# A change to a kernel

A Trainium2 kernel in raw Bass. Each change is traced through the code before it is run; then its result is given, and at the end why.

## The inputs

From the reference program:

~~~python
D_MODEL = 1024
BATCH = 1
SEQ = 256
DEPTH = 2
DEC_BATCH = 8
DEC_SEQ = 4
PAST_LEN = 2048
PAGE_SIZE = 128
D_MIX = D_MODEL
D_A = D_MIX // 4
D_B = D_MIX // 4
D_C = D_MIX // 4
D_D = D_MIX - D_A - D_B - D_C
CONV_A_W = 31
CONV_C_W = 3
CHUNK = 128
N_HEADS_B = 4
HD_B = D_B // N_HEADS_B
POOL_WINDOWS = (2, 4, 8, 16)
N_POOL_GROUPS = 4
POOL_GC = D_D // N_POOL_GROUPS
POOL_PAST = 15
D_IN = 2 * D_A + 2 * D_B + 3 * D_C + D_D
SPLIT_POINTS = (D_A, 2 * D_A, 2 * D_A + D_B, 2 * D_A + 2 * D_B, 2 * D_A + 2 * D_B + D_C,
                2 * D_A + 2 * D_B + 2 * D_C, 2 * D_A + 2 * D_B + 3 * D_C)
D_FF = (7 * D_MODEL) // 2
N_EXPERTS = 8
TOP_K = 2
MOE_BLOCK = 128
N_DENSE = (DEPTH + 1) // 2
N_MOE = DEPTH // 2
ALPHA = (2.0 * DEPTH) ** 0.25
BETA = (8.0 * DEPTH) ** -0.25
LN_EPS = 1e-5
kernel_name = "hymba_conv_gmlp_pool_deepnorm_decode"
~~~

The reference program's inputs, by name, type and shape:

~~~text
x_prompt: float32 [1, 256, 1024]
x_sample: float32 [8, 4, 1024]
state_conv_a: float32 [2, 8, 30, 256]
state_conv_c: float32 [2, 8, 2, 256]
state_pool_d: float32 [2, 8, 15, 256]
ln_in_g: float32 [1024]
ln_in_b: float32 [1024]
w_in: float32 [2, 1024, 2048]
conv_a_w: float32 [2, 31, 256]
conv_a_b: float32 [2, 256]
ln_a_g: float32 [2, 256]
ln_a_b: float32 [2, 256]
ln_v_g: float32 [2, 256]
ln_v_b: float32 [2, 256]
w_s: float32 [2, 4, 128, 128]
b_s: float32 [2, 4, 128]
conv_c_w: float32 [2, 3, 256]
w_pool: float32 [2, 4, 64, 64]
pool_scale: float32 [2, 256]
w_out: float32 [2, 1024, 1024]
ln_mix_g: float32 [2, 1024]
ln_mix_b: float32 [2, 1024]
w_ff_gate: float32 [1, 1024, 3584]
w_ff_up: float32 [1, 1024, 3584]
w_ff_down: float32 [1, 3584, 1024]
w_router: float32 [1, 1024, 8]
w_e_gate: float32 [1, 8, 1024, 3584]
w_e_up: float32 [1, 8, 1024, 3584]
w_e_down: float32 [1, 8, 3584, 1024]
ln_ffn_g: float32 [2, 1024]
ln_ffn_b: float32 [2, 1024]
~~~

## The kernel

This version passes the check below. Parts that the changes do not touch are left out, as marked.

~~~python
from contextlib import ExitStack
import numpy as np
import concourse.bass as bass
from concourse import mybir
ALU = mybir.AluOpType
ACT = mybir.ActivationFunctionType
AX_X = mybir.AxisListType.X
F32 = mybir.dt.float32
F32R = mybir.dt.float32r
I32 = mybir.dt.int32
U32 = mybir.dt.uint32
P = 128
DEPTH, D_MODEL, SEQ, DEC_BATCH, DEC_SEQ = 2, 1024, 256, 8, 4
N_SAMPLE = DEC_BATCH * DEC_SEQ
TOKENS = SEQ + N_SAMPLE
KB = D_MODEL // P
# ... lines 17 to 20 left out
D_FF, N_EXPERTS = 3584, 8
# ... lines 22 to 24 left out
TT = 3
TC = TOKENS + 2
XW = 304
TILE_ROWS = [P, P, TOKENS - 2 * P]
SLOTS = 6
SPLIT = 3
FPC = 2
CH = KB * FPC * P
GROUPS = FB // FPC
GC = 512
# ... lines 35 to 40 stand in the diff
LEVELS = (TOKENS - 1) // W
CAND = LEVELS * N_EXPERTS
N_ITEMS = N_EXPERTS + MAX_EXTRA + 1
PAIRS = N_EXPERTS // 2
# ... lines 45 to 56 left out
Z_BLOCKS = [2, 3, 0, 1, 6, 7, 4, 5, 14, 15, 12, 13, 8, 9, 10, 11]
# ... lines 58 to 68 left out
    at = 2 * KB + layer * VEC_LAYER
# ... lines 70 to 75 left out
    at = 0
# ... lines 77 to 81 left out
def build(nc, t_in, t_out):
    ctx = ExitStack()
    with ctx:
        def sb(name, shape, dt=F32):
            return ctx.enter_context(nc.sbuf_tensor(name, shape, dt))
        def sem(name):
            return ctx.enter_context(nc.semaphore(name))
# ... lines 89 to 100 left out
        ext_at = (nc.sbuf_base + 31) // 32 * 32
# ... lines 102 to 104 left out
        assert ext_at + 2 * 4 * KB * W <= nc.sbuf_base
        work_at = (nc.sbuf_base + 31) // 32 * 32
        work = sb("work", [P, FB * TOKENS])
        assert nc.sbuf_base == work_at + 4 * FB * TOKENS
# ... lines 109 to 111 left out
        odd_at = nc.sbuf_base + (P - nc.sbuf_base) % 512
        ws_t = sb("ws_t", [P, DEPTH, HEADS, CHUNK])
        ws_s = sb("ws_s", [N_SAMPLE, DEPTH, HEADS, N_SAMPLE])
# ... lines 115 to 122 stand in the diff
        w_router = sb("w_router", [P, KB, N_EXPERTS])
        rstd_at = (nc.sbuf_base + 31) // 32 * 32
        rstd_bc = sb("rstd_bc", [P, TC])
        assert nc.sbuf_base == rstd_at + 4 * TC
        scat = nc.alloc_sbuf_tensor_at("scat0", [P, TOKENS], F32R, offset=rstd_at)
        var_tok = sb("var_tok", [P, TT])
        rstd_tok = sb("rstd_tok", [P, TT])
        minus_half = sb("minus_half", [P, TT])
# ... lines 131 to 137 stand in the diff
            v = buf[:, at:at + n]
            if len(dims) == 2:
# ... lines 140 to 143 left out
        at = 0
        acc_a_w, at = part(work, at, MB, TC)
        sig_w, at = part(work, at, MB, TC)
        gv_w, at = part(work, at, MB, TC)
        gu_w, at = part(work, at, MB, TC)
        cc_w, at = part(work, at, MB, TC)
        acc_a, sig, gv, gu, cc = (v[:, :, 0:TOKENS] for v in (acc_a_w, sig_w, gv_w, gu_w, cc_w))
        vn, at = part(work, at, MB, TOKENS)
        sq_s, at = part(work, at, MB, TOKENS)
        acc_c, at = part(work, at, MB, LEN_C)
        sum_a, at = part(work, at, MB, LEN_D)
        sum_b, at = part(work, at, MB, LEN_D)
        v_tok, at = part(work, at, TT, MB * P)
# ... lines 157 to 176 left out
        at = 0
        gate_e, at = part(work, at, 2, GC)
        sel_w, _ = part(bs[:, :, :, :].rearrange("p l b t -> p (l b t)"), 0, TT, W)
        def over_work(name, shape):
# ... lines 181 to 183 left out
            assert at <= FB * TOKENS
            return t
        h_tok_hi = over_work("h_tok_hi", [P, TT, D_MODEL])
        h_tok_lo = over_work("h_tok_lo", [P, TT, D_MODEL])
        sel = over_work("sel", [P, TT, 2 * W])
        at = 0
        def slots_of(x):
            flat = x[:, :, :].rearrange("p k t -> p (k t)")
            return flat[:, 0:2 * KB * W].rearrange("p (e k n) -> p e k n", e=2, k=KB)
        xs_hi, xs_lo = slots_of(x_hi), slots_of(x_lo)
# ... lines 194 to 199 stand in the diff
        a_hi = [v[:, 0:GB * W].rearrange("p (f n) -> p f n", f=GB) for v in (ad_hi, odd_hi)]
        a_lo = [v[:, 0:GB * W].rearrange("p (f n) -> p f n", f=GB) for v in (ad_lo, odd_lo)]
# ... lines 202 to 205 left out
        slot_gate, at = part(ybuf, at, 2)
        item_pos, at = part(ybuf, at, TT, N_ITEMS)
        item_gate, at = part(ybuf, at, TT, N_ITEMS)
        logit, at = part(ybuf, at, TT, N_EXPERTS)
        logit_t, at = part(ybuf, at, TOKENS)
        key, at = part(ybuf, at, TT, N_EXPERTS)
        hot1, at = part(ybuf, at, TT, N_EXPERTS)
        hot2, at = part(ybuf, at, TT, N_EXPERTS)
        chosen, at = part(ybuf, at, TT, N_EXPERTS)
        cand_pos, at = part(ybuf, at, TT, CAND)
        cand_gate, at = part(ybuf, at, TT, CAND)
        col, at = part(ybuf, at, 8, TT)
        counts, at = part(ybuf, at, N_EXPERTS)
        is_extra, at = part(ybuf, at, CAND)
        extra_rank, at = part(ybuf, at, CAND)
        picked, at = part(ybuf, at, MAX_EXTRA, CAND)
        tmp, at = part(ybuf, at, max(MAX_EXTRA, CAND) * CAND)
        tab_f, at = part(ybuf, at, 1 + MAX_EXTRA)
        assert at <= KB * TOKENS
        def const(name, dims=None):
            a, n = cst_at(name)
            v = cst[:, a:a + n]
            return v.rearrange("p (a b) -> p a b", a=dims) if dims else v
        ident = const("ident")
        before = const("before")
# ... lines 231 to 257 left out
        logits_ready, logits_out, logits_turned = sem("logits_ready"), sem("logits_out"), sem("logits_turned")
        h_turned, h_tok_hi_done, h_tok_lo_done = sem("h_turned"), sem("h_tok_hi_done"), sem("h_tok_lo_done")
# ... lines 260 to 265 stand in the diff
        table_ready, chosen_top = sem("table_ready"), sem("chosen_top")
        chunk_done = sem("chunk_done")
# ... lines 268 to 271 left out
        sel_ready, sel_w_ready, gathered = sem("sel_ready"), sem("sel_w_ready"), sem("gathered")
        x_hi_done, x_lo_done = sem("x_hi_done"), sem("x_lo_done")
        sel_turned, scat_ready = sem("sel_turned"), sem("scat_ready")
        e_silu, e_act, a_turned = sem("e_silu"), sem("e_act"), sem("a_turned")
        a_hi_done, a_lo_done = sem("a_hi_done"), sem("a_lo_done")
        y_lo_done, y_hi_done, scattered, added = (sem("y_lo_done"), sem("y_hi_done"), sem("scattered"),
                                            sem("added"))
# ... lines 279 to 288 left out
        for layer in range(DEPTH):
            for j, c in enumerate(Z_CHUNKS):
                stream.append((t_in["w_in"][layer, 0, c], z_ready, 16 * layer + FPC * (j + 1)))
            for j, c in enumerate(OUT_CHUNKS):
                whole.append(len(stream))
                done = (w_out_done, 3 * layer + j + 1) if j < 3 else (proj_ready, KB * (proj_uses + 1))
                stream.append((t_in["w_out"][layer, c, 0], *done))
            proj_uses += 1
            if layer == 0:
# ... lines 298 to 300 left out
                for g in range(GROUPS):
                    done = (down_chunk, FPC * (g + 1)) if g < GROUPS - 1 else (proj_ready, 8 * proj_uses + 8)
# ... lines 303 to 339 left out
        def _(sp):
# ... lines 341 to 370 left out
            n_items = sp.value_load(table[0:1, 0:1], min_val=N_EXPERTS, max_val=N_EXPERTS + MAX_EXTRA)
# ... lines 372 to 376 left out
            y_out = t_out["y_t"].rearrange("(k p) t -> p k t", p=P)
            for q in range(4):
                sp.wait_ge(ln_out, OUT_AT["ffn1"] + 2 * (q + 1))
                sp.dma_start(y_out[:, 2 * q:2 * q + 2, :], h[:, 2 * q:2 * q + 2, :]).then_inc(st_y, 16)
            sp.wait_ge(st_y, 64)
        @block.tensor
        def _(pe):
# ... lines 384 to 431 left out
            def w_parts(out, c, at, hi, lo, first, last):
                slot = cut_no(c) % SPLIT
# ... lines 434 to 437 left out
            def z_first_chunk(c0, i, norm=None):
                c = c0 + i
                slot = cut_no(c) % SPLIT
# ... lines 441 to 482 left out
            def z_block(layer, n, c0):
                if layer == 0 and n == 4:
                    c = c0 + n // FPC
                    slot, at = cut_no(c) % SPLIT, Z_BLOCKS[n] % FPC * P
# ... lines 487 to 593 left out
            def dense(c0, norm):
                first = [(which, f) for which in range(2) for f in range(FPC)]
                pe.wait_ge(lo_done, cut_no(c0) + 2)
                pe.wait_ge(bias_lo, DEFERRED.index("mix0") + 1)
                for k in range(KB):
# ... lines 599 to 601 left out
                    for which, f in first:
                        last = w_parts(bank[2 * f + which][:, 0:TC], c0 + which, k * FPC * P + f * P,
                                       x_hi[:, k, 0:TC], x_lo[:, k, 0:TC], k == 0, k == KB - 1)
                        if k == KB - 1:
                            last.then_inc(up_ready if which else gate_ready, 1)
# ... lines 607 to 691 left out
            def gather_pair(p, q, first=False):
# ... lines 693 to 701 left out
                last.then_inc(gathered, 1)
# ... lines 703 to 710 left out
            def turn_pair(p, q):
                pe.wait_ge(x_rows_in, 32 * p)
# ... lines 713 to 716 left out
                last.then_inc(gathered, 1)
            def gather_one(n, half):
                pe.wait_ge(sel_ready, PAIRS + n - N_EXPERTS + 1)
# ... lines 720 to 725 left out
                last.then_inc(gathered, 1)
            def parts(out, hi, lo, w_at, columns, first, last):
                slot = (CUT0 + w_at) % SPLIT
                for n, (x, w) in enumerate(((hi, w_hi), (hi, w_lo), (lo, w_hi))):
                    ins = mm(out, x, w[slot][:, columns], start=(first and n == 0), stop=(last and n == 2),
# ... lines 731 to 736 left out
            for q in range(4):
                if q >= 2:
# ... lines 739 to 750 stand in the diff
                        pe.wait_ge(lo_done, i * CPI + CUT0 + p + 1)
                        for k in range(KB // 2):
                            kk = half * (KB // 2) + k
                            last = parts(out, xs_hi[:, e, kk, :], xs_lo[:, e, kk, :], p, slice(k * GC, (k + 1) * GC),
                                         kk == 0, kk == KB - 1)
                        last.then_inc(chunk_done, 1)
                def turn(g):
                    pe.wait_ge(e_act, i * E_GROUPS + g + 1)
                    for f in range(GB):
                        last = nc.tensor.transpose(bank[6][:, f * W:(f + 1) * W], gate_e[:, g % 2, f * P:(f + 1) * P],
                                                   ident)
                    last.then_inc(a_turned, 1)
                def down(g, half):
# ... lines 764 to 766 left out
                    for f in range(GB // 2):
                        ff = half * (GB // 2) + f
                        for d in range(2):
                            at = f * D_MODEL + d * 512
                            last = parts(bank[4 + d][:, :], a_hi[g % 2][:, ff, :], a_lo[g % 2][:, ff, :], p,
# ... lines 772 to 784 stand in the diff
                        pe.wait_ge(e_act, i * E_GROUPS + g - 1)
# ... lines 786 to 791 stand in the diff
                    if g == E_GROUPS - 1:
                        turn(g)
                    down(g - 1, 1)
                if after == "pair":
                    turn_pair(x_next, 0)
                    turn_pair(x_next, 1)
                if after == "one":
                    gather_one(i + 1, 0)
                down(E_GROUPS - 1, 0)
                if after == "pair":
                    for q in (2, 3):
# ... lines 803 to 826 stand in the diff
                    out = bank[SCATTER_BANKS[d]][:, 0:TOKENS]
                    for q in of:
                        mm(out, y_hi[q][:, d, :], scat[q][:, :], start=(q == of[0]), stop=False)
# ... lines 830 to 842 stand in the diff
        def _(act):
            A = nc.scalar.activation
# ... lines 845 to 847 left out
            def ln_squares(name, x, sq):
                for b in range(LN_BLOCKS[name]):
                    act.wait_ge(ln_xc, LN_AT[name] + b + 1)
                    A(sq[:, b, :], x[:, b, :], ACT.Square).then_inc(ln_sq, 1)
# ... lines 852 to 865 left out
            def cut(c):
# ... lines 867 to 874 left out
                A(w_hi[n % SPLIT][:, :], ring[c % SLOTS][:, :], ACT.Copy).then_inc(hi_done, 1)
            def bias_parts(bias):
                A(x_hi[:, :, TOKENS:TOKENS + 1], vec[:, bias:bias + KB].unsqueeze(2), ACT.Copy).then_inc(bias_hi, 1)
            def scaled_hi(name, x, g, first=0, last=KB):
                for b in range(first, last):
                    act.wait_ge(ln_xc, LN_AT[name] + b + 1)
                    A(x_hi[:, b, 0:TOKENS], x[:, b, :], ACT.Copy, scale=vec[:, g + b:g + b + 1]).then_inc(in_hi_done, 1)
# ... lines 882 to 886 left out
            def mixer(layer, c0):
# ... lines 888 to 935 left out
                A(v_tok[:, 0:2, :], bank[6][:, :].rearrange("p (t n) -> p t n", t=2), ACT.Copy).then_inc(v_tok_act, 1)
                act.wait_ge(v_turned, 2 * layer + 2)
                A(v_tok[0:N_SAMPLE, 2, :], bank[7][0:N_SAMPLE, 0:MB * P], ACT.Copy).then_inc(v_tok_act, 1)
# ... lines 939 to 972 left out
            def hidden_hi(f):
# ... lines 974 to 976 left out
                A(ad_hi[:, f % 2 * TOKENS:(f % 2 + 1) * TOKENS], act_d[:, f, :], ACT.Copy).then_inc(act_hi_done, 1)
# ... lines 978 to 1007 left out
            for n, (t, half) in enumerate(TURNS):
# ... lines 1009 to 1012 left out
                A(h_tok_hi[0:rows, t, half * 512:(half + 1) * 512], bank[2 + 2 * t + half][0:rows, :],
                  ACT.Copy).then_inc(h_tok_hi_done, 1)
            act.wait_ge(route, 5)
            A(col[:, 2, :], col[:, 2, :], ACT.Exp).then_inc(exp_done, 1)
            def pair_hi(p, q):
                act.wait_ge(gathered, 4 * p + q + 1)
                A(xs_hi[:, :, 2 * q:2 * q + 2, :], bank[2 + q % 2][:, :].rearrange("p (k e n) -> p e k n", k=2, e=2),
                  ACT.Copy).then_inc(x_hi_done, 1)
            def tokens_hi(n, half):
                act.wait_ge(gathered, 4 * PAIRS + 2 * (n - N_EXPERTS) + half + 1)
                A(xs_hi[:, 1, 4 * half:4 * half + 4, :], bank[2 + half][:, :].rearrange("p (k n) -> p k n", k=4),
                  ACT.Copy).then_inc(x_hi_done, 1)
            for q in range(4):
# ... lines 1026 to 1032 stand in the diff
                            act.wait_ge(chunk_done, i * CPI + SPLIT + item_place["gate", g, 1] + 1)
                            if g >= 2:
                                act.wait_ge(a_turned, i * E_GROUPS + g - 1)
                            A(gate_e[:, g % 2, :], bank[2 * (g % 2)][:, :], ACT.Silu).then_inc(e_silu, 1)
                        if kind == "parts":
                            act.wait_ge(a_turned, i * E_GROUPS + g + 1)
                            A(a_hi[g % 2], bank[6][:, :].rearrange("p (f n) -> p f n", f=GB),
                              ACT.Copy).then_inc(a_hi_done, 1)
                    if CUT_AHEAD <= p < CPI:
                        item_arrived(act, i, p)
                        act.wait_ge(chunk_done, i * CPI + p + 1)
                        A(w_hi[(CUT0 + p) % SPLIT][:, :], ring[(START + p) % SLOTS][:, :], ACT.Copy).then_inc(hi_done, 1)
                if after == "pair":
                    pair_hi(x_next, 0)
                    pair_hi(x_next, 1)
                if after == "one":
                    tokens_hi(i + 1, 0)
                def cut_next():
                    for p in range(CUT_AHEAD):
                        item_arrived(act, i + 1, p)
                        act.wait_ge(chunk_done, i * CPI + CPI + p + 1)
                        A(w_hi[(CUT0 + p) % SPLIT][:, :], ring[(START + p) % SLOTS][:, :], ACT.Copy).then_inc(hi_done, 1)
                if n_items is None:
                    cut_next()
# ... lines 1057 to 1077 stand in the diff
            with act.Fori(N_EXPERTS - 1, n_items) as i:
                item(i, 1, "one", None, n_items)
            large_ln("ffn1", r, vec_at("ln_ffn_g", 1), vec_at("ln_ffn_b", 1))
        @block.vector
        def _(dve):
# ... lines 1083 to 1094 left out
            def cut(c):
                n = cut_no(c)
                dve.wait_ge(hi_done, n + 1)
                V.tensor_tensor(w_lo[n % SPLIT][:, :], ring[c % SLOTS][:, :], w_hi[n % SPLIT][:, :].bitcast(F32),
                                ALU.subtract).then_inc(lo_done, 1)
            def bias_parts(bias):
                n = DEFERRED_BIAS.index(bias)
                dve.wait_ge(bias_hi, n + 1)
                V.tensor_tensor(x_lo[:, :, TOKENS:TOKENS + 1], vec[:, bias:bias + KB].unsqueeze(2),
                                x_hi[:, :, TOKENS:TOKENS + 1].bitcast(F32), ALU.subtract).then_inc(bias_lo, 1)
            def scaled_lo(name, x, g, b):
                dve.wait_ge(in_hi_done, in_cuts(name) + b + 1)
                V.scalar_tensor_tensor(out=x_lo[:, b, 0:TOKENS], in0=x[:, b, :], scalar=vec[:, g + b:g + b + 1],
                                       in1=x_hi[:, b, 0:TOKENS].bitcast(F32), op0=ALU.mult,
                                       op1=ALU.subtract).then_inc(in_lo_done, 1)
# ... lines 1110 to 1161 left out
            def mixer(layer, c0):
# ... lines 1163 to 1192 left out
                def sample_sums():
                    for b in range(MB):
                        dve.wait_ge(prods, MB * layer + b + 1)
                        V.tensor_reduce(sample_cols(acc_a[:, b, :]), prod_s[layer][b], AX_X, ALU.add).then_inc(summed_s, 1)
# ... lines 1197 to 1426 left out
            def step(ins):
                steps[0] += 1
                ins.then_inc(route, 1)
                dve.wait_ge(route, steps[0])
            def over_experts(v):
                return v.unsqueeze(2).broadcast_to([P, TT, N_EXPERTS])
            rank8 = const("rank8").unsqueeze(1).broadcast_to([P, TT, N_EXPERTS])
# ... lines 1434 to 1449 left out
            def top(values, hot, best):
                V.tensor_reduce(best, values, AX_X, ALU.max).then_inc(chosen_top, 1)
# ... lines 1452 to 1469 left out
            V.tensor_tensor(chosen[:, :, :], chosen[:, :, :], valid, ALU.mult).then_inc(chosen_ready, 1)
            step(V.tensor_tensor(col[:, 2, :], col[:, 1, :], col[:, 0, :], ALU.subtract))
            dve.wait_ge(pad_ready, 3)
            def tokens_low(*turns):
                for n in turns:
# ... lines 1475 to 1477 left out
                    V.tensor_tensor(h_tok_lo[0:rows, t, at], bank[2 + 2 * t + half][0:rows, :],
                                    h_tok_hi[0:rows, t, at].bitcast(F32), ALU.subtract).then_inc(h_tok_lo_done, 1)
# ... lines 1480 to 1482 left out
            item_p = item_pos[:, :, 0:N_EXPERTS]
# ... lines 1484 to 1490 left out
                        last = V.tensor_scalar(sel[0:rows, t, e * W:(e + 1) * W], const("slot")[0:rows, :],
                                               item_pos[0:rows, t, column], None, ALU.is_equal)
# ... lines 1493 to 1505 left out
            def extra_items():
# ... lines 1507 to 1527 left out
                step(V.tensor_tensor(square, const("earlier", CAND),
                                     is_extra[:, :].unsqueeze(1).broadcast_to([P, CAND, CAND]), ALU.mult))
# ... lines 1530 to 1538 left out
                for src, dst in ((cand_pos, item_pos), (cand_gate, item_gate)):
# ... lines 1540 to 1547 left out
                    yield
                prod = tmp[:, 0:MAX_EXTRA * CAND].rearrange("p (a b) -> p a b", a=MAX_EXTRA)
                step(V.tensor_tensor(prod, picked[:, :, :],
                                     const("cand_expert").unsqueeze(1).broadcast_to([P, MAX_EXTRA, CAND]), ALU.mult))
                yield
                step(V.tensor_reduce(tab_f[:, 1:1 + MAX_EXTRA], prod, AX_X, ALU.add))
                yield
                step(V.tensor_reduce(tab_f[:, 0:1], is_extra[:, :], AX_X, ALU.add))
                yield
# ... lines 1557 to 1562 stand in the diff
                                bank[2 + q % 2][:, :].rearrange("p (k e n) -> p e k n", k=2, e=2),
                                xs_hi[:, :, 2 * q:2 * q + 2, :].bitcast(F32), ALU.subtract).then_inc(x_lo_done, 1)
            def tokens_lo(n, half):
                dve.wait_ge(x_hi_done, 4 * PAIRS + 2 * (n - N_EXPERTS) + half + 1)
                V.tensor_tensor(xs_lo[:, 1, 4 * half:4 * half + 4, :],
                                bank[2 + half][:, :].rearrange("p (k n) -> p k n", k=4),
# ... lines 1569 to 1581 stand in the diff
                            dve.wait_ge(e_silu, i * E_GROUPS + g + 1)
# ... lines 1583 to 1589 stand in the diff
                            if g == 1 and after == "pair":
                                select(bass.ds(2 * x_next, 1), bass.ds(2 * x_next + 1, 1))
                            if g == 3 and after == "pair":
                                dve.wait_ge(row_sums, x_next)
                                V.tensor_scalar(slot_row[:, :], bank[7][:, 300:304:2], float(TOKENS), None,
                                                ALU.add).then_inc(slot_row_ready, 1)
                            if g == 3 and after == "one":
                                select(bass.ds(i + 1, 1))
                        if kind == "parts":
                            dve.wait_ge(a_hi_done, i * E_GROUPS + g + 1)
                            V.tensor_tensor(a_lo[g % 2], bank[6][:, :].rearrange("p (f n) -> p f n", f=GB),
                                            a_hi[g % 2].bitcast(F32), ALU.subtract).then_inc(a_lo_done, 1)
                    if CUT_AHEAD <= p < CPI:
                        dve.wait_ge(hi_done, i * CPI + CUT0 + p + 1)
                        V.tensor_tensor(w_lo[(CUT0 + p) % SPLIT][:, :], ring[(START + p) % SLOTS][:, :],
                                        w_hi[(CUT0 + p) % SPLIT][:, :].bitcast(F32), ALU.subtract).then_inc(lo_done, 1)
# ... lines 1606 to 1609 left out
                if after == "one":
                    tokens_lo(i + 1, 0)
                def cut_next():
                    for p in range(CUT_AHEAD):
                        dve.wait_ge(hi_done, i * CPI + CPI + CUT0 + p + 1)
                        V.tensor_tensor(w_lo[(CUT0 + p) % SPLIT][:, :], ring[(START + p) % SLOTS][:, :],
                                        w_hi[(CUT0 + p) % SPLIT][:, :].bitcast(F32), ALU.subtract).then_inc(lo_done, 1)
                if n_items is None:
                    cut_next()
# ... lines 1619 to 1624 stand in the diff
                                           in0=bank[4 + half][:, :].rearrange("p (k n) -> p k n", k=4),
# ... lines 1626 to 1634 stand in the diff
                    return
                dve.wait_ge(r_start, KB)
                for d in range(KB):
                    dve.wait_ge(scattered, n_scat * KB + d + 1)
                    V.tensor_tensor(r[:, d, :], r[:, d, :], bank[SCATTER_BANKS[d]][:, 0:TOKENS],
                                    ALU.add).then_inc(added, 1)
                if after == "one":
# ... lines 1642 to 1659 stand in the diff
        @block.gpsimd
        def _(pool):
            G = nc.gpsimd
            def layer_norm_root(name):
                n = LNS.index(name)
                pool.wait_ge(ln_ve, n + 1)
                G.tensor_tensor(rstd_tok[:, :], var_tok[:, :], minus_half[:, :], ALU.pow).then_inc(ln_rs, 1)
            G.memset(w_pool[:, :, :, :], 0.0).then_inc(pool_set, 1)
            pool.wait_ge(pool_set, 1)
            def load_past(layer):
                for ext, past, src, done in ((ext_a, PAST_A, "past_a", past_a), (ext_c, PAST_C, "past_c", past_c),
                                             (ext_d, POOL_PAST, "past_d", past_d)):
                    for b in range(MB):
                        v = samples_of(ext, b, past, 0, past)
                        s = t_in[src][layer, b * P:(b + 1) * P]
                        for half in range(2):
                            lo = 4 * half
                            G.dma_start(v[:, lo:lo + 4, :], s[:, lo:lo + 4, :]).then_inc(done, 16)
# ... lines 1678 to 1697 left out
            def store_rows(layer, ext, past, name, done):
                for b in range(MB):
                    G.dma_start(t_out[name + "_p"][layer, b * P:(b + 1) * P], ext[:, b, SEQ:SEQ + past]).then_inc(done, 16)
                    G.dma_start(t_out[name + "_s"][layer, b * P:(b + 1) * P],
                                samples_of(ext, b, past, DEC_SEQ, DEC_SEQ + past)).then_inc(done, 16)
            for layer in range(DEPTH):
# ... lines 1704 to 1711 left out
                for b in range(MB):
                    G.dma_start(t_out["v_p"][layer, b * P:(b + 1) * P], vn[:, b, SEQ - CHUNK:SEQ]).then_inc(st_v, 16)
                    G.dma_start(t_out["v_s"][layer, b * P:(b + 1) * P], vn[:, b, SEQ:TOKENS]).then_inc(st_v, 16)
# ... lines 1715 to 1718 left out
                layer_norm_root(f"mix{layer}")
# ... lines 1720 to 1724 left out
                if layer + 1 == DEPTH:
                    pool.wait_ge(st_v, 64 * DEPTH)
# ... lines 1727 to 1742 stand in the diff
PARAMS = 3 * DEPTH + 1
_OUTS = {"y_t": (D_MODEL, TOKENS), "conv_a_p": (DEPTH, MB * P, PAST_A), "conv_a_s": (DEPTH, MB * P, DEC_BATCH, PAST_A),
# ... lines 1745 to 1753 left out
def constants():
# ... lines 1755 to 1760 left out
    c["slot"] = np.tile(np.arange(W), (P, 1))
    c["rank8"] = np.tile(N_EXPERTS - np.arange(N_EXPERTS), (P, 1))
# ... lines 1763 to 1765 left out
    c["earlier"] = np.tile(np.tril(np.ones((CAND, CAND)), -1).reshape(-1), (P, 1))
# ... lines 1767 to 1769 left out
def kernel(**inputs):
# ... lines 1771 to 1774 left out
    rows = np.concatenate([x["x_prompt"].reshape(SEQ, D_MODEL), x["x_sample"].reshape(N_SAMPLE, D_MODEL)])
# ... lines 1776 to 1797 left out
    t_out = {k: nc.dram_tensor(f"out_{k}", s, F32, kind="ExternalOutput").ap() for k, s in _OUTS.items()}
# ... lines 1799 to 1811 left out
~~~

## The check

Each version is built for the chip and then run in the instruction-level simulator with its race detector on. The run must end, and the outputs must be finite and agree with the reference within bounds. A version can fail by a data race, a semaphore race, a deadlock, NaN or inf, wrong values, a read of memory that it has not written, or a refusal by the build. The simulator fills memory that was never written with NaN and refuses most reads of bytes that still belong to an earlier tile. The race detector takes semaphore waits and drains, with what follows from them, as order. Queue order serves between TensorE's matmuls and transposes, except in the row-tile case below; on another engine it does not order a compute instruction's write after an earlier compute instruction's read, whatever the distance. It also counts as data races, when nothing orders them, two engines on one PSUM bank and 32-partition quadrant, reads included; two matmuls from different row tiles of one tiling mode into one bank and quadrant; and two Pool instructions in which different Q7 cores both read or both write the same 16 partitions, the cores being counted from each operand's start partition. A wait on an engine's compute instruction covers its earlier compute instructions. Most reads of SBUF or PSUM bytes last written under another tensor's name are refused, padding included.

## Change 1, to the kernel above

~~~diff
--- before.py
+++ after.py
@@ -35,6 +35,7 @@
 E_GROUPS = D_FF // GC
 GB = GC // P
 CPI = 6 * E_GROUPS
+TABLED = N_EXPERTS - 2
 assert CPI % SLOTS == 0 and CPI % SPLIT == 0
 W = 128
 MAX_EXTRA = 2 * TOKENS // (W + 1)
@@ -115,8 +116,9 @@
         assert odd_at + 2 * 4 * GB * W <= nc.sbuf_base
         num_at = (nc.sbuf_base + 4 * TT * W + 31) // 32 * 32
         bs = sb("bs", [P, DEPTH, MB, TOKENS])
-        assert num_at + 8 * TT <= nc.sbuf_base
+        assert num_at + 32 + 8 * TT <= nc.sbuf_base
         row_num = nc.alloc_sbuf_tensor_at("row_num", [P, TT, 2], F32R, offset=num_at)
+        token_row = nc.alloc_sbuf_tensor_at("token_row", [P, 2, TT], U32, offset=num_at + 32)
         pool_at = (nc.sbuf_base + 31) // 32 * 32
         w_pool = sb("w_pool", [P, DEPTH, MB, P])
         assert pool_at + 128 + 4 * TOKENS <= nc.sbuf_base
@@ -131,7 +133,7 @@
         table = sb("table", [1, 1 + MAX_EXTRA], I32)
         slot_row = sb("slot_row", [P, 2], U32)
         x_rows = nc.alloc_sbuf_tensor_at("x_rows", [P, 2, D_MODEL], F32, offset=h_at)
-        token_rows = nc.dram_tensor("token_rows", [TT * P, D_MODEL], F32, kind="Internal").ap()
+        token_rows = nc.dram_tensor("token_rows", [TT * P + TABLED * W, D_MODEL], F32, kind="Internal").ap()
         bank = [ctx.enter_context(nc.psum_tensor(f"bank{i}", [P, 512], F32)) for i in range(8)]
         def part(buf, at, *dims):
             n = int(np.prod(dims))
@@ -194,6 +196,8 @@
         y_hi = [nc.alloc_sbuf_tensor_at(f"y_hi{e}", [P, KB, W], F32R, offset=o) for e, o in enumerate((ext_at, h_at))]
         y_lo = [nc.alloc_sbuf_tensor_at(f"y_lo{e}", [P, KB, W], F32R, offset=o + 4 * KB * W)
                 for e, o in enumerate((ext_at, h_at))]
+        y_rows = [nc.alloc_sbuf_tensor_at(f"y_rows{e}", [P, D_MODEL], F32, offset=ext_at + 4 * D_MODEL * e) for e in range(2)]
+        mix_rows = [[x_rows[:, 0, :], x_rows[:, 1, :]], [y_rows[0][:, :], y_rows[1][:, :]], [x_rows[:, 0, :], x_rows[:, 1, :]]]
         scat = [scat, nc.alloc_sbuf_tensor_at("scat1", [P, TOKENS], F32R, offset=-(-pool_at // 128) * 128)]
         odd_hi = nc.alloc_sbuf_tensor_at("odd_hi", [P, GB * W], F32R, offset=odd_at)
         odd_lo = nc.alloc_sbuf_tensor_at("odd_lo", [P, GB * W], F32R, offset=odd_at + 4 * GB * W)
@@ -260,6 +264,10 @@
         pad_ready, r_start = sem("pad_ready"), sem("r_start")
         rows_staged, rows_out, row_sums = sem("rows_staged"), sem("rows_out"), sem("row_sums")
         row_num_set = sem("row_num_set")
+        y_out, y_rows_out, token_row_ready = sem("y_out"), sem("y_rows_out"), sem("token_row_ready")
+        y_rows_free, mix_scaled = sem("y_rows_free"), sem("mix_scaled")
+        mix_rows_in = [sem(f"mix_rows_in{t}") for t in range(TT)]
+        rows_mixed, mix_turned, mix_added = sem("rows_mixed"), sem("mix_turned"), sem("mix_added")
         slot_row_ready, x_rows_in = sem("slot_row_ready"), sem("x_rows_in")
         route, exp_done, chosen_ready, pos_ready = (sem("route"), sem("exp_done"),
                                                     sem("chosen_ready"), sem("pos_ready"))
@@ -739,12 +747,28 @@
                     pe.wait_ge(x_lo_done, q - 1)
                 gather_pair(0, q, True)
             pe.sem_inc(chunk_done, SPLIT)
-            pe.sem_inc(added, (PAIRS + 1) * KB)
-            pe.sem_inc(scattered, PAIRS * KB)
-            def item(i, e, x_from, n_scat, after, x_next=None, begun=False):
-                def hidden(kind, g, halves=(0, 1), i=i, e=e, x_from=x_from):
+            pe.sem_inc(added, N_EXPERTS * KB)
+            pe.sem_inc(scattered, (N_EXPERTS - 1) * KB)
+            for s in (sel_w_ready, sel_turned, scat_ready):
+                pe.sem_inc(s, TABLED)
+            for s in (y_hi_done, y_lo_done):
+                pe.sem_inc(s, 2 * TABLED)
+            def turn_mix(n):
+                t, half = n // 2, n % 2
+                rows = TILE_ROWS[t]
+                pe.wait_ge(rows_mixed, t + 1)
+                if n:
+                    pe.wait_ge(mix_added, n)
+                for k in range(4):
+                    kk = 4 * half + k
+                    last = nc.tensor.transpose(bank[7][:, k * P:k * P + rows], mix_rows[t][0][0:rows, kk * P:(kk + 1) * P],
+                                               ident[0:rows, 0:rows])
+                last.then_inc(mix_turned, 1)
+            def item(i, e, x_from, after, x_next=None, tabled=False):
+                n_scat = i if after == "one" else N_EXPERTS - 1
+                def hidden(kind, g):
                     out = bank[2 * (g % 2) + (kind == "up")][:, 0:GC]
-                    for half in halves:
+                    for half in range(2):
                         p = item_place[kind, g, half]
                         if kind == "gate" and g == 0:
                             pe.wait_ge(x_lo_done, x_from + (half + 1 if after == "one" else 2 * half + 2))
@@ -772,13 +796,15 @@
                                          slice(at, at + 512), g == 0 and ff == 0,
                                          g == E_GROUPS - 1 and ff == GB - 1)
                     last.then_inc(chunk_done, 1)
-                hidden("gate", 0, (1,) if begun else (0, 1))
-                pe.wait_ge(sel_w_ready, i + 1)
-                pe.wait_ge(added, (n_scat + 1) * KB)
-                for t in range(TT):
-                    rows = TILE_ROWS[t]
-                    last = nc.tensor.transpose(bank[7][:, t * P:t * P + rows], sel_w[0:rows, t, :], ident[0:rows, 0:rows])
-                last.then_inc(sel_turned, 1)
+                hidden("gate", 0)
+                if not tabled:
+                    pe.wait_ge(sel_w_ready, i + 1)
+                    pe.wait_ge(added, (n_scat + 1) * KB)
+                    for t in range(TT):
+                        rows = TILE_ROWS[t]
+                        last = nc.tensor.transpose(bank[7][:, t * P:t * P + rows], sel_w[0:rows, t, :],
+                                                   ident[0:rows, 0:rows])
+                    last.then_inc(sel_turned, 1)
                 hidden("up", 0)
                 for g in range(1, E_GROUPS):
                     if g >= 2:
@@ -786,6 +812,8 @@
                     hidden("gate", g)
                     if g == 3 and after == "pair":
                         number_rows(x_next)
+                    if after == "hold" and not tabled:
+                        turn_mix(g - 1)
                     turn(g - 1)
                     hidden("up", g)
                     down(g - 1, 0)
@@ -803,24 +831,18 @@
                         pe.wait_ge(x_lo_done, 4 * x_next + q - 1)
                         turn_pair(x_next, q)
                 down(E_GROUPS - 1, 1)
-                if after == "pair":
-                    hidden("gate", 0, (0,), i + 1, 0, 4 * x_next)
                 if after == "one":
                     gather_one(i + 1, 1)
-                if after == "hold":
+                if after != "one":
                     return
                 pe.wait_ge(scat_ready, i + 1)
                 of = (0, 1)
                 for d in range(KB):
                     if d % 4 == 0:
                         pe.wait_ge(y_lo_done, i * 2 + d // 4 + 1)
-                    if d == 5 and after == "pair":
-                        pe.wait_ge(x_lo_done, 4 * x_next + 3)
-                    if d == 6 and after == "pair":
-                        pe.wait_ge(x_lo_done, 4 * x_next + 4)
-                    if d == 5 and after == "one":
+                    if d == 5:
                         pe.wait_ge(x_lo_done, 4 * PAIRS + 2 * (i + 1 - N_EXPERTS) + 1)
-                    if d == 6 and after == "one":
+                    if d == 6:
                         pe.wait_ge(x_lo_done, 4 * PAIRS + 2 * (i + 1 - N_EXPERTS) + 2)
                     if d == 7:
                         pe.wait_ge(added, (n_scat + 1) * KB + 1)
@@ -830,13 +852,13 @@
                         last = mm(out, y_lo[q][:, d, :], scat[q][:, :], start=False, stop=(q == of[-1]))
                     last.then_inc(scattered, 1)
             for j in range(PAIRS - 1):
-                item(2 * j, 0, 4 * j, j + PAIRS, "hold", begun=j > 0)
-                item(2 * j + 1, 1, 4 * j, j + PAIRS, "pair", j + 1)
-            item(N_EXPERTS - 2, 0, 4 * (PAIRS - 1), N_EXPERTS - 1, "hold", begun=True)
+                item(2 * j, 0, 4 * j, "hold", tabled=True)
+                item(2 * j + 1, 1, 4 * j, "pair", j + 1, tabled=True)
+            item(N_EXPERTS - 2, 0, 4 * (PAIRS - 1), "hold")
             pe.wait_ge(table_ready, 1)
             n_items = pe.value_load(table[0:1, 0:1], min_val=N_EXPERTS, max_val=N_EXPERTS + MAX_EXTRA)
             with pe.Fori(N_EXPERTS - 1, n_items) as i:
-                item(i, 1, 2 * i, i, "one")
+                item(i, 1, 2 * i, "one")
             for _ in ln_sums("ffn1", r, sq_l, lambda b: pe.wait_ge(added, n_items * KB + b + 1)):
                 pass
         @block.scalar
@@ -1026,7 +1048,7 @@
                 pair_hi(0, q)
             for s in (st_a, st_c, st_d):
                 act.wait_ge(s, 64 * DEPTH)
-            def item(i, e, after, x_next=None, n_items=None):
+            def item(i, e, after, x_next=None, n_items=None, tabled=False):
                 for p in range(CPI + 1):
                     for kind, g in before_split(p):
                         if kind == "silu":
@@ -1057,21 +1079,28 @@
                 else:
                     with act.If(i < n_items - 1):
                         cut_next()
+                if after == "pair":
+                    pair_hi(x_next, 2)
+                    pair_hi(x_next, 3)
                 act.wait_ge(chunk_done, i * CPI + SPLIT + CPI)
+                if tabled:
+                    act.wait_ge(y_rows_free, i + 1)
+                    for half in range(2):
+                        A(y_rows[e][:, 512 * half:512 * half + 512], bank[4 + half][:, :], ACT.Copy).then_inc(y_out, 1)
+                    return
                 act.wait_ge(scat_ready, i + 1)
                 if e:
                     act.wait_ge(r_start, KB)
+                else:
+                    act.wait_ge(mix_turned, 4)
                 for half in range(2):
                     A(y_hi[e][:, 4 * half:4 * half + 4, :], bank[4 + half][:, :].rearrange("p (k n) -> p k n", k=4),
                       ACT.Copy, scale=slot_gate[:, e:e + 1]).then_inc(y_hi_done, 1)
-                if after == "pair":
-                    pair_hi(x_next, 2)
-                    pair_hi(x_next, 3)
                 if after == "one":
                     tokens_hi(i + 1, 1)
             with act.Fori(0, PAIRS - 1) as j:
-                item(2 * j, 0, "hold")
-                item(2 * j + 1, 1, "pair", j + 1)
+                item(2 * j, 0, "hold", tabled=True)
+                item(2 * j + 1, 1, "pair", j + 1, tabled=True)
             item(N_EXPERTS - 2, 0, "hold")
             act.wait_ge(table_ready, 1)
             n_items = act.value_load(table[0:1, 0:1], min_val=N_EXPERTS, max_val=N_EXPERTS + MAX_EXTRA)
@@ -1557,6 +1586,27 @@
                 step(V.tensor_scalar(tab_f[:, 0:1], tab_f[:, 0:1], float(N_EXPERTS), None, ALU.add))
                 yield
                 V.tensor_copy(table[0:1, :], tab_f[0:1, :]).then_inc(table_ready, 1)
+                yield
+                step(V.tensor_scalar(key[:, :, :], rank8, float(N_EXPERTS - TABLED), None, ALU.is_gt))
+                yield
+                step(V.scalar_tensor_tensor(out=logit[:, :, :], in0=item_p, scalar=float(W), in1=key[:, :, :],
+                                            op0=ALU.is_lt, op1=ALU.mult))
+                yield
+                step(V.tensor_scalar(key[:, :, :], rank8, -float(W), float(TT * P + W * N_EXPERTS - TOKENS),
+                                     ALU.mult, ALU.add))
+                yield
+                step(V.tensor_tensor(key[:, :, :], key[:, :, :], item_p, ALU.add))
+                yield
+                step(V.tensor_tensor(key[:, :, :], key[:, :, :], logit[:, :, :], ALU.mult))
+                yield
+                for which, at in ((hot1, 6), (chosen, 7)):
+                    step(V.tensor_tensor(logit[:, :, :], key[:, :, :], which[:, :, :], ALU.mult))
+                    yield
+                    step(V.tensor_reduce(col[:, at, :], logit[:, :, :], AX_X, ALU.add))
+                    yield
+                step(V.tensor_tensor(col[:, 7, :], col[:, 7, :], col[:, 6, :], ALU.subtract))
+                yield
+                V.tensor_scalar(token_row[:, :, :], col[:, 6:8, :], float(TOKENS), None, ALU.add).then_inc(token_row_ready, 1)
             def pair_lo(p, q):
                 dve.wait_ge(x_hi_done, 4 * p + q + 1)
                 V.tensor_tensor(xs_lo[:, :, 2 * q:2 * q + 2, :],
@@ -1569,13 +1619,31 @@
                                 xs_hi[:, 1, 4 * half:4 * half + 4, :].bitcast(F32), ALU.subtract).then_inc(x_lo_done, 1)
             for q in range(4):
                 pair_lo(0, q)
-            def item(i, e, n_scat, after, x_next=None, n_items=None, beside=iter(())):
-                for t in range(TT):
-                    rows = TILE_ROWS[t]
-                    last = V.tensor_scalar(sel_w[0:rows, t, :], const("slot")[0:rows, :],
-                                           item_pos[0:rows, t, bass.ds(i, 1)], item_gate[0:rows, t, bass.ds(i, 1)],
-                                           ALU.is_equal, ALU.mult)
-                last.then_inc(sel_w_ready, 1)
+            def mix(t):
+                rows = TILE_ROWS[t]
+                first, second = mix_rows[t]
+                dve.wait_ge(mix_rows_in[t], 32)
+                V.tensor_scalar(first[0:rows, :], first[0:rows, :], col[0:rows, 4, t:t + 1], None,
+                                ALU.mult).then_inc(mix_scaled, 1)
+                dve.wait_ge(mix_scaled, t + 1)
+                V.scalar_tensor_tensor(out=first[0:rows, :], in0=second[0:rows, :], scalar=col[0:rows, 5, t:t + 1],
+                                       in1=first[0:rows, :], op0=ALU.mult, op1=ALU.add).then_inc(rows_mixed, 1)
+            def add_mix(n):
+                t, half = n // 2, n % 2
+                rows = TILE_ROWS[t]
+                dve.wait_ge(mix_turned, n + 1)
+                part_r = r[:, 4 * half:4 * half + 4, t * P:t * P + rows]
+                V.tensor_tensor(part_r, part_r, bank[7][:, :].rearrange("p (k n) -> p k n", k=4)[:, :, 0:rows],
+                                ALU.add).then_inc(mix_added, 1)
+            def item(i, e, after, x_next=None, n_items=None, beside=iter(()), tabled=False):
+                n_scat = i if after == "one" else N_EXPERTS - 1
+                if not tabled:
+                    for t in range(TT):
+                        rows = TILE_ROWS[t]
+                        last = V.tensor_scalar(sel_w[0:rows, t, :], const("slot")[0:rows, :],
+                                               item_pos[0:rows, t, bass.ds(i, 1)], item_gate[0:rows, t, bass.ds(i, 1)],
+                                               ALU.is_equal, ALU.mult)
+                    last.then_inc(sel_w_ready, 1)
                 for p in range(CPI + 1):
                     for kind, g in before_split(p):
                         if kind == "act":
@@ -1583,7 +1651,12 @@
                             dve.wait_ge(chunk_done, i * CPI + SPLIT + item_place["up", g, 1] + 1)
                             V.tensor_tensor(gate_e[:, g % 2, :], gate_e[:, g % 2, :], bank[2 * (g % 2) + 1][:, :],
                                             ALU.mult).then_inc(e_act, 1)
-                            if g == 0:
+                            if after == "hold" and not tabled:
+                                if g:
+                                    add_mix(g - 1)
+                                if g in (0, 2, 4):
+                                    mix(g // 2)
+                            if g == 0 and not tabled:
                                 dve.wait_ge(sel_turned, i + 1)
                                 V.tensor_scalar(scat[e][:, :], bank[7][:, 0:TOKENS], 0.0, None, ALU.is_gt)
                                 V.tensor_reduce(slot_gate[:, e:e + 1], bank[7][:, 0:TOKENS], AX_X, ALU.max).then_inc(scat_ready, 1)
@@ -1619,6 +1692,11 @@
                 else:
                     with dve.If(i < n_items - 1):
                         cut_next()
+                if after == "pair":
+                    pair_lo(x_next, 2)
+                    pair_lo(x_next, 3)
+                if tabled:
+                    return
                 for half in range(2):
                     dve.wait_ge(y_hi_done, i * 2 + half + 1)
                     V.scalar_tensor_tensor(out=y_lo[e][:, 4 * half:4 * half + 4, :],
@@ -1626,9 +1704,6 @@
                                            scalar=slot_gate[:, e:e + 1],
                                            in1=y_hi[e][:, 4 * half:4 * half + 4, :].bitcast(F32), op0=ALU.mult,
                                            op1=ALU.subtract).then_inc(y_lo_done, 1)
-                if after == "pair":
-                    pair_lo(x_next, 2)
-                    pair_lo(x_next, 3)
                 if after == "one":
                     tokens_lo(i + 1, 1)
                 if after == "hold":
@@ -1642,18 +1717,18 @@
                     V.memset(scat[0][:, :].bitcast(F32), 0.0)
             V.tensor_copy(row_num[:, :, :], const("row_no").unsqueeze(2).broadcast_to([P, TT, 2])).then_inc(row_num_set, 1)
             beside = extra_items()
-            item(0, 0, PAIRS, "hold", beside=beside)
-            item(1, 1, PAIRS, "pair", 1, beside=beside)
+            item(0, 0, "hold", beside=beside, tabled=True)
+            item(1, 1, "pair", 1, beside=beside, tabled=True)
             for _ in beside:
                 pass
             with dve.Fori(1, PAIRS - 1) as j:
-                item(2 * j, 0, j + PAIRS, "hold")
-                item(2 * j + 1, 1, j + PAIRS, "pair", j + 1)
-            item(N_EXPERTS - 2, 0, N_EXPERTS - 1, "hold")
+                item(2 * j, 0, "hold", tabled=True)
+                item(2 * j + 1, 1, "pair", j + 1, tabled=True)
+            item(N_EXPERTS - 2, 0, "hold")
             dve.wait_ge(table_ready, 1)
             n_items = dve.value_load(table[0:1, 0:1], min_val=N_EXPERTS, max_val=N_EXPERTS + MAX_EXTRA)
             with dve.Fori(N_EXPERTS - 1, n_items) as i:
-                item(i, 1, i, "one", None, n_items)
+                item(i, 1, "one", None, n_items)
             ln_centre("ffn1", r)
             ln_variance("ffn1")
             ln_scale("ffn1", r)
@@ -1727,16 +1802,34 @@
                     pool.wait_ge(ln_xn, OUT_AT["mix1"] + KB)
                     for v in (h_tok_hi, h_tok_lo, sel):
                         G.memset(v[:, 2, :].bitcast(F32), 0.0).then_inc(pad_ready, 1)
+                    pool.sem_inc(y_rows_free, 2)
                     for t in range(TT):
                         pool.wait_ge(rows_staged, t + 1)
                         G.dma_start(token_rows[t * P:(t + 1) * P, :], x_rows[:, t % 2, :]).then_inc(rows_out, 16)
                     pool.wait_ge(rows_out, 16 * TT)
-                    for pair in range(1, PAIRS):
-                        pool.wait_ge(slot_row_ready, pair)
-                        for e in range(2):
-                            G.indirect_dma_start(
-                                out=x_rows[:, e, :], out_offset=None, in_=token_rows[:, :],
-                                in_offset=bass.IndirectOffsetOnAxis(slot_row[:, e:e + 1], 0)).then_inc(x_rows_in, 16)
+                    def fetch(out, at, done, n=TT * P):
+                        G.indirect_dma_start(out=out, out_offset=None, in_=token_rows[0:n, :],
+                                             in_offset=bass.IndirectOffsetOnAxis(at, 0)).then_inc(done, 16)
+                    for i in range(TABLED):
+                        if i % 2:
+                            pair = i // 2 + 1
+                            pool.wait_ge(slot_row_ready, pair)
+                            for e in range(2):
+                                fetch(x_rows[:, e, :], slot_row[:, e:e + 1], x_rows_in)
+                        pool.wait_ge(y_out, 2 * (i + 1))
+                        at = TT * P + i * W
+                        G.dma_start(token_rows[at:at + W, :], y_rows[i % 2][:, :]).then_inc(y_rows_out, 16)
+                        pool.wait_ge(y_rows_out, 16 * (i + 1))
+                        pool.sem_inc(y_rows_free, 1)
+                    pool.wait_ge(token_row_ready, 1)
+                    pool.wait_ge(gathered, 4 * PAIRS)
+                    for t in range(TT):
+                        if t == 2:
+                            pool.wait_ge(mix_turned, 2)
+                        rows = TILE_ROWS[t]
+                        for c in range(2):
+                            fetch(mix_rows[t][c][0:rows, :], token_row[0:rows, c, t:t + 1], mix_rows_in[t],
+                                  TT * P + TABLED * W)
                 layer_norm_root(f"ffn{layer}")
             for s in (st_a, st_c, st_d, st_v):
                 pool.wait_ge(s, 64 * DEPTH)
~~~

### Trace

1. Hunks in order.
   - `TABLED = 6`.
   - `token_row` goes at `num_at + 32`. `token_rows` grows from 384 to 1152 rows.
   - `y_rows[0/1]` alias `ext_at`. `mix_rows` are x_rows, y_rows, x_rows.
   - New semaphores cover the y_rows stores, the mix fetches and the mix.
   - PE: pre-increments change, `turn_mix` writes bank 7, sel turning and scatter are skipped when tabled, and `begun` goes.
   - ACT: tabled items copy banks 4/5 to `y_rows`; `pair_hi` 2 and 3 move earlier.
   - DVE: token numbers are computed, `mix` and `add_mix` are added, and tabled items skip `sel_w`, `scat` and `y_lo`.
   - Pool: stores y_rows and fetches mix rows.

2. Space. `token_row` is 2·3·4 = 24 bytes, and the assert covers `num_at + 32 + 24` inside `bs`, which is 2·MB·288·4 bytes. `row_num` is also 24 bytes, so it ends before +32. The two y_rows take 8192 bytes, equal to the asserted `2 * 4 * KB * W`. `token_row` and `row_num` do not overlap.

3. Token numbers. `rank8` is 8 − e, and `is_gt` 2 selects experts 0..5. `key` = −128(8−e) + 384 + 1024 − 288 = 96 + 128e. Adding the position and then `TOKENS` gives 384 + 128e + pos, the row stored by item e at `TT * P + i * W`. Unselected choices give row 288, a padding row; `h_tok_hi` and `h_tok_lo` padding is zeroed, and the staging lines are left out. The largest index is 1151, inside 1152. The gates in `col` 4 and 5 come from left-out lines.

4. Can pre-increments break counts? `y_hi_done` starts at 12, and item 6 waits for 13 and 14. `sel_w_ready` starts at 6, and item 6 waits for 7. `added` starts at 64; item 6 waits for (7+1)·8 = 64, and item 7 also for 64, with its scatter adding from there. `scattered` starts at 56, and DVE item 7 waits for 57. The later engine increments follow chunk waits on PE, so they come after these increments. Counts agree.

5. y_rows reuse. Pool gives `y_rows_free` 2, then one per store. ACT item 0 needs 1, item 1 needs 2, and item 2 needs 3, which follows item 0's `y_rows_out`. Pool sends item i after `y_out` 2(i+1). Item 5 completes at 96 on `y_rows_out`, then the fetches begin. Both sides are held.

6. Banks 4/5 after a tabled item: can PE item i+1 overwrite before ACT copies? Lines 764-766 are left out. ACT's copies precede its later `hi_done` cuts in item i+1. DVE's matching cut waits for those, and PE's `down` chunk needs `lo_done`. That chain orders the copies before chunk 8 or so.

7. x_rows and y_hi aliases. The mix fetch waits for `gathered` 16, after the last `turn_pair`. The tile 2 fetch waits for `mix_turned` 2, after tile 0 is transposed. `y_hi[0]` (over y_rows) is written after `mix_turned` 4, so tile 1 is spent. `y_hi[1]` (over x_rows) is written in item 7 after PE chunk counts that follow `turn_mix(5)`. Each overwrite has its wait.

8. r before `add_mix`: `add_mix` itself has no `r_start` wait. Its producers are in left-out lines. `y_hi[1]` over h waits for it, and x_rows at the same h bytes is staged long before the mix rows return, so a chain probably exists; the printed lines cannot settle it.

9. Mix progress in item 6.
   - DVE act 0 runs mix(0).
   - PE at g=1 runs `turn_mix(0)`; act 1 runs `add_mix(0)`.
   - PE at g=2 runs `turn_mix(1)` after `mix_added` 1; act 2 runs `add_mix(1)` and mix(1).
   - g=3 and 4 turn tile 1, and act 4 runs mix(2), whose fetch needed only `mix_turned` 2.
   - g=5 and 6 turn tile 2, and act 6 runs `add_mix(5)`.
   
   No cycle appears. Shapes hold: 4·128 columns fill one bank, and tile 2 uses 32 rows.

10. Bank 7 at the start of item 6. PE transposes `sel_w` into bank 7 and increments `sel_turned`. DVE at act 0 executes in this order: the `e_act` multiply; `if g in (0, 2, 4): mix(g // 2)`, which ends with `rows_mixed` = 1; then `dve.wait_ge(sel_turned, i + 1)`, `V.tensor_scalar(scat[e]..., bank[7]...)` and `V.tensor_reduce(slot_gate..., bank[7]...)`, which gives `scat_ready`. So `rows_mixed` reaches 1 before either bank 7 read. PE at g=1 runs gate 1, then `turn_mix(0)`, whose only wait is `pe.wait_ge(rows_mixed, t + 1)`; `if n:` skips `mix_added` for n = 0. The transposes then write bank 7, columns 0 to 511, over the 288 columns DVE is still to read or is reading. There is no `scat_ready` wait.

11. Does another wait order it? `if g >= 2` skips the `e_act` wait at g=1, and `turn(0)`'s `e_act` wait comes after `turn_mix` and is given before mix(0) anyway. The remaining candidate is `lo_done` in `hidden("gate", 1)`, chunks 4 and 5 if the places follow issue order. It would cover the reads only if DVE does act 0 before cutting chunk 5. `before_split` is left out. Cut p waits for chunk p−3; act 0 needs chunk 3, which matches cut 6. An act 0 placed at split 6 or 7 leaves cuts 4 and 5 before it, so `lo_done` says nothing of the scat reads. The explicit `e_act` wait at g ≥ 2 also suggests cuts are not relied on for this. The Trainium skill's PSUM page says that a TensorE write and a VectorE read in one bank and quadrant collide and are not arbitrated by hardware.

12. Other bank 7 uses: `turn_mix(n)` for n ≥ 1 waits for `mix_added`, and item 7's sel turning waits for `sel_w_ready` 8, which follows `add_mix(5)` on DVE. `number_rows` is for "pair" items only. These are closed.

13. Moved `pair_hi`/`pair_lo` 2 and 3: PE turns q = 2, 3 after `x_lo_done`, and the next gate 0 waits for `x_lo_done` of the pair. DVE pair_lo follows `x_hi_done`. Order holds, and removing `begun` leaves gate 0 whole.

14. Weighing: the one open place is `turn_mix(0)` against DVE's two bank 7 reads in item 6. No printed wait closes it, and the only thing that could is the unseen placement of act 0. The forecast is a data race on PSUM bank 7, with some doubt for that placement.

Verdict before the run: it fails with a data race (chance of passing: 36 in 100).

### Result

The version failed with a data race.

~~~text
PsumBankConflict: PSUM bank conflict (core 0): PE WRITE(bank7) and the earlier DVE READ(bank7) both use PSUM bank 7, partitions 0-31, and nothing orders them: the earlier instruction is DVE instruction #1110 and engine PE is only synchronized with DVE instructions through #1108.
Prior Instruction I-13547 : DVE TensorReduce out=[dt.float32@ybuf_set:[[2304, 128], [1, 1]]] in=[dt.float32@bank7_set:[[512, 128], [1, 288]]] op=AluOpType.max axis=AxisListType.X  update:S[scat_ready]++1
Current Instruction I-7975 :  PE Matmult wait:S[rows_mixed]>=1 out=[dt.float32@bank7_set:[[512, 128], [1, 128]]] in=[dt.float32@cst_set:[[1251, 128], [1, 128]], dt.float32@x_rows_52_set:[[2048, 128], [1, 128]]] start_tensor_calc=True stop_tensor_calc=True is_transpose=True tile_size=(128, 128) tile_position=(0, 0) 
~~~

## Trying a fix

Step 10 found this fault. PE's Matmult waiting for `rows_mixed` 1 is `turn_mix(0)`; DVE #1110 is item 6's TensorReduce giving `scat_ready`; PE is synchronized only through #1108. A wait for `scat_ready` 7 in `turn_mix(0)` covers both bank 7 reads.

~~~diff
--- before.py
+++ after.py
@@ -760,4 +760,6 @@
                 if n:
                     pe.wait_ge(mix_added, n)
+                else:
+                    pe.wait_ge(scat_ready, TABLED + 1)
                 for k in range(4):
                     kk = 4 * half + k
~~~

`scat_ready` starts at 6 and item 6's reduce makes it 7, so the wait covers that read and the `scat` read before it. No cycle appears: after `rows_mixed`, DVE needs only `sel_turned` 7, which PE gives before `hidden("up", 0)`. Later halves keep their `mix_added` waits. The main risk is a hidden fault further on, such as `add_mix` on `r` without an `r_start` wait of its own, whose producer is not printed; the reuse of `h` bytes makes it likely ordered. Chance of passing: 82 in 100.

The patched version passed the check.

The run confirms that the wait for `scat_ready` at `TABLED + 1` orders the first mix transpose after both bank 7 reads, and that no second fault shows in the check; the patched version was not run on a chip. It cures the fault. Raising `rows_mixed` after the reads on DVE would also serve. The forecast's remark on `r` rested on left-out lines.

## Why change 1 failed

The deciding rule is in the check: a wait on a compute instruction covers that instruction and the earlier compute instructions on its engine, not later ones. The code puts the signal before the reads.

Before the change no `turn_mix` existed. The next sel transposes were held by `sel_w_ready`, and `number_rows`, whose body is left out, likely by the `e_act` wait at g=3.

A chip is exposed too: the Trainium skill's PSUM page says that a TensorE write and a VectorE read in one bank and quadrant are not arbitrated.

The trace in hindsight. Step 10 decided it and holds.

Step 11 rested on the left-out `before_split` and `item_place` and guessed that `lo_done` does not cover act 0; the message settles this, since no wait on PE reached the two reads. Steps 6 and 8 also rested on left-out lines: the copies out of banks 4 and 5, and the producers of `r` before `add_mix`. The patched version has the same lines there and passes, so neither is a fault in the check; that says nothing about a chip.

To carry over. When a change gives a PSUM bank a new TensorE writer, check that some wait ahead of its write covers, directly or through another engine, the last access by another engine to the same bank and quadrant; a signal earlier in the reading engine's program does not by itself cover later reads.
